# A change to a kernel

A Trainium2 kernel in raw Bass. Each change is traced through the code before it is run; then its result is given, and at the end why.

## The inputs

From the reference program:

~~~python
D_MODEL = 2048
BATCH = 1
SEQ = 256
DEPTH = 1
MIX_WIDTH = D_MODEL
ATTN_HEAD_DIM = 64
ATTN_WIDTH = MIX_WIDTH // 2
ATTN_HEADS = ATTN_WIDTH // ATTN_HEAD_DIM
DILATION_PATTERNS = ((128, 1), (512, 4), (2048, 16))
QBLK = 128
GLA_WIDTH = MIX_WIDTH - ATTN_WIDTH
GLA_HEADS = 4
GLA_KEY_WIDTH = GLA_WIDTH // 2
GLA_HEAD_DK = GLA_KEY_WIDTH // GLA_HEADS
GLA_HEAD_DV = GLA_WIDTH // GLA_HEADS
GLA_GATE_RANK = 16
GLA_GATE_TAU = 16.0
GLA_CHUNK = 64
FFN_HIDDEN = -(-(8 * D_MODEL) // (3 * 256)) * 256
REL_BUCKETS = 32
REL_MAX_DISTANCE = 1024
NORM_EPS = 1e-6
IN_SIZES = (ATTN_WIDTH, ATTN_WIDTH, ATTN_WIDTH,
            GLA_KEY_WIDTH, GLA_KEY_WIDTH, GLA_WIDTH, GLA_WIDTH, 2 * GLA_GATE_RANK)
IN_WIDTH = 3 * ATTN_WIDTH + 2 * GLA_KEY_WIDTH + 2 * GLA_WIDTH + 2 * GLA_GATE_RANK
RET_HEADS = 4
RET_QK_DIM = 64
RET_V_DIM = 128
RET_WIDTH = RET_HEADS * RET_V_DIM
RET_CHUNK = 128
RET_COLS = 2 * RET_HEADS * RET_QK_DIM + 2 * RET_WIDTH
RWKV_HEADS = 8
RWKV_A_RANK = 96
def setup_inputs(seed=0):
    out = dict(first_inputs(seed))
    for name, value in second_inputs(seed + 1).items():
        if name != "x":
            out[name + "_2"] = value
    return out
def setup_inputs(seed=0):
    import zlib
    import numpy as np
    out = dict(_drawn_inputs(seed))
    spreads = {}
    factors = {'attn_norm_w': 2.85,
     'gla_gate_b_fwd': 4.306,
     'gla_gate_b_bwd': 4.354,
     'gla_norm_w': 6.629,
     'ffn_norm_w': 3.98,
     'rwkv_w_up_2': 64.0,
     'rwkv_a0_2': 8.0,
     'rwkv_k_k_2': 200.0,
     'rwkv_k_a_2': 8.0,
     'rwkv_ln_w_2': 64.0,
     'rwkv_ln_b_2': 200.0,
     'ffn_conv_b_2': 31.779,
     'norm_mix_2': 4.142,
     'norm_ffn_2': 12.69}
    for name, (base, spread) in spreads.items():
        noise = np.random.default_rng([zlib.crc32(name.encode()), seed]).standard_normal(out[name].shape)
        drawn = base * np.exp(spread * noise) if base else spread * noise
        out[name] = __import__('jax').numpy.asarray(drawn.astype(out[name].dtype))
    for name, factor in factors.items():
        out[name] = (out[name] * factor).astype(out[name].dtype)
    return out
~~~

## The kernel

This version passes the check below. Parts that the changes do not touch are left out, as marked.

~~~python
from contextlib import ExitStack
import math
import numpy as np
import concourse.bass as bass
from concourse import mybir
ALU = mybir.AluOpType
ACT = mybir.ActivationFunctionType
AX = mybir.AxisListType.X
F32 = mybir.dt.float32
R32 = mybir.dt.float32r
ds = bass.ds
P = 128
# ... lines 13 to 30 left out
GN_EPS = 64e-5
MH, MD = 8, 128
F2 = 5632
RCOLS = 2 * RH * RK + 2 * RH * RV
WCOLS = 3 * RWW + DRANK + ARANK + GGRANK
CH = 64
NCH = S // CH
LOADS = 4
UK, UN = 4, 512
UNIT = UK * UN // 2
SPLITS = 4
AHEAD = 3
LINE = 256
MOVED = ((64, 64, 64, 64), (192, 192, 192, 192))
OCT, HALF = P // 8, P // 2
COLS = {}
_n = 0
for _name, _w in (("attn_norm_w", 16), ("ffn_norm_w", 16), ("norm_mix_2", 16), ("norm_ffn_2", 16), ("c_2", 16),
# ... lines 49 to 55 stand in the diff
NCOLS = _n
def t5_bucket(rel):
    nb = BUCKETS // 2
    n = np.abs(rel)
    exact = nb // 2
    large = exact + (np.log(np.maximum(n, 1) / exact) / math.log(MAXDIST / exact) * (nb - exact)).astype(np.int64)
    return np.where(rel > 0, nb, 0) + np.where(n < exact, n, np.minimum(large, nb - 1))
def constants():
    i = np.arange(P)
# ... lines 65 to 71 stand in the diff
    b = 1
    while b < CH:
        near = r // (2 * b) == c // (2 * b)
        parts.append((f"lvlT{b}", near & (r % (2 * b) < b) & (c % (2 * b) >= b)))
        if b == 1:
            parts.append(("lvl1", near & (c % (2 * b) < b) & (r % (2 * b) >= b)))
        b *= 2
    tok = np.arange(S)
    off = tok[None, :] - tok[:, None]
    parts.append(("carry", np.broadcast_to(np.tile(tok % CH != 0, 4), (P, 4 * S))))
    far = np.arange(2 * S) - (S - 1)
    count = sum(((far % dil == 0) & (np.abs(far) <= win // 2)).astype(np.float64) for win, dil in PATTERNS)
    lnc = np.where(count > 0, np.log(np.maximum(count, 1)), -1e30)
    parts.append(("lncount", np.broadcast_to(lnc, (P, 2 * S))))
    g = np.log1p(-np.exp2(-5.0 - np.arange(RH)))
    d = tok[None, :] - i[:, None]
    ret = np.where(d[:, None, :] >= 0, np.exp(g[None, :, None] * np.maximum(d, 0)[:, None, :]), 0.0) * RK ** -0.5
    parts.append(("retdecay", ret.reshape(P, -1)))
    dist = np.where(off <= 0, -off, 1e34)
    parts.append(("distance", dist.reshape(ST, P, S).transpose(1, 0, 2).reshape(P, -1)))
    hot = np.zeros((P, 2 * S))
    m = np.arange(2 * S - 1)
    hot[t5_bucket(m - (S - 1)), m] = 1
    parts.append(("onehot", hot))
    at, n = {}, 0
    for name, a in parts:
        at[name] = (n, n + a.shape[1])
        n += a.shape[1]
    return np.concatenate([np.asarray(a, np.float32) for _, a in parts], axis=1), at
class Kit:
    def __init__(self, nc, ctx, ins, at):
        self.nc, self.ins, self.at = nc, ins, at
# ... lines 104 to 122 left out
        self.col = sb("col", [P, NCOLS])
# ... lines 124 to 147 left out
    def move(self, first, units):
        self.moved.append((first, first + units))
# ... lines 150 to 162 left out
    def sem(self, name):
        return self.nc.alloc_semaphore(name=name)
    def first_sem(self, name):
        self.first_sems.append(self.nc.alloc_semaphore(name=name))
# ... lines 167 to 178 left out
    def cols(self, name, k):
        return self.col[:, COLS[name] + k:COLS[name] + k + 1]
# ... lines 181 to 190 left out
def load(kit, sp, l, i, src, split=None):
    rows = src.shape[1]
# ... lines 193 to 195 left out
        half = src[:, h * rows // 2:(h + 1) * rows // 2, :] if rows > 1 else src[:, :, h * UNIT:(h + 1) * UNIT]
        sp.dma_start(raw_half(kit, 2 * l + h).rearrange("p (k n) -> p k n", k=half.shape[1]), half
                     ).then_inc(kit.weights_in[(2 * l + h) % (2 * LOADS)], 16)
def block_src(w, u, col):
    return w[u * UK * P:(u + 1) * UK * P, ds(col, UN)].rearrange("(k p) n -> p k n", p=P)
def load_block(kit, sp, l, i, w, col):
    for u in range(4):
        load(kit, sp, l + u, i, block_src(w, u, col))
# ... lines 204 to 207 left out
def wait_raw(kit, act, m, i=0):
    act.wait_ge(kit.weights_in[m % (2 * LOADS)], 16 * (m // (2 * LOADS) + 1) + 32 * i)
def split_hi(kit, act, n, i, m=None):
# ... lines 211 to 216 left out
def split_lo(kit, dve, n, i, m=None):
    dve.wait_ge(kit.w_hi, n + 1 + 16 * i)
    raw = raw_half(kit, n if m is None else m)
    hi, lo = kit.slots(n, i)
    kit.nc.vector.tensor_tensor(lo, raw, hi.bitcast(F32), ALU.subtract).then_inc(kit.w_lo, 1)
def multiply_block(kit, pe, x, form, j, n0, i, use, mid=None):
# ... lines 223 to 259 left out
def bring_root(kit, col=33):
    kit.nc.scalar.activation(kit.stat[:, col:col + 1], kit.c("ones")[:, 0:1], ACT.Sqrt)
# ... lines 262 to 266 left out
        self.kit, self.weight, self.down, self.wide, self.out = kit, weight, down, wide, out
# ... lines 268 to 281 left out
        kit, stat = self.kit, self.kit.stat
# ... lines 283 to 286 left out
        kit, nc, stat = self.kit, self.kit.nc, self.kit.stat
# ... lines 288 to 300 left out
        kit, nc, stat = self.kit, self.kit.nc, self.kit.stat
# ... lines 302 to 308 left out
        kit, at = self.kit, self.kit.stat[:, 18 + t:19 + t]
# ... lines 310 to 315 left out
        self.kit.nc.scalar.activation(wide, wide, ACT.Copy, scale=self.kit.stat[:, 20 + t:21 + t]).then_inc(self.s_finals, 1)
# ... lines 317 to 328 left out
        self.store(sp, 0, 2 * UN, 4 * UN, x[:, 0, 2 * UN:4 * UN])
        for n, (a, b) in enumerate(self.LAST):
            sp.wait_ge(self.s_final, 2 + n)
            self.store(sp, 1, a, b, x[:, 1, a:b])
        sp.wait_ge(self.s_stored, 16 * 6)
def keep_busy(kit, count, bank=7, col=0):
    for _ in range(count):
        kit.nc.tensor.transpose(kit.ps[:, bank, col:col + P], kit.c("ident"), kit.c("ident"))
def spread(kit, out, col):
    return kit.nc.tensor.transpose(out, col.broadcast_to([P, P]), kit.c("ident"))
class Ada:
    def __init__(self, kit, w, acc):
        self.kit, self.w, self.acc = kit, w, acc
    def source(self, lead, j, s):
        w = self.kit.ins["w_ada_2"][0]
        if lead < 8:
            rows = w[ds(OCT * (16 * lead + s) + 16 * OCT * j, OCT), 0:16 * UN]
        elif lead < 10:
# ... lines 347 to 353 stand in the diff
            sp.wait_ge(kit.ada_acc, 2 * (a - 1) + 16 * j)
        for s in (2 * m, 2 * m + 1):
            sp.dma_start(self.w[:, m % 2, s % 2, :], self.source(lead, j, s)).then_inc(kit.ada_w[s % 4], 16)
    def scalar(self, lead, s):
        name, first = ("c_oct", 0) if lead < 8 else ("c_half", 8) if lead < 10 else ("c_2", lead)
        return self.kit.cols(name, 16 * (lead - first) + s)
    def product(self, dve, lead, j, s, acc=None, prior=None, c=None):
        nc, kit = self.kit.nc, self.kit
        m, k = s // 2, s % 2
        acc = self.acc if acc is None else acc
        dve.wait_ge(kit.ada_w[s % 4], 64 * lead + 64 * j + 16 * (s // 4 + 1))
        w, c = self.w[:, m % 2, k, :], self.scalar(lead, s) if c is None else c
        if s == 0 and lead in (0, 8, 10, 11):
            step = nc.vector.tensor_scalar(acc, w, c, None, ALU.mult)
        else:
            dve.wait_ge(kit.ada_acc, 16 * lead + s + 16 * j)
            step = nc.vector.scalar_tensor_tensor(acc, w, c, acc if prior is None else prior, ALU.mult, ALU.add)
        step.then_inc(kit.ada_acc, 1)
    def sums(self, pe, bank, mask, acc):
        kit, (a, b) = self.kit, self.kit.at[mask]
# ... lines 374 to 378 left out
    def summed(self, lead, bank, mask):
        kit, (a, b) = self.kit, self.kit.at[mask]
        n, first, bias = b - a, 8 * lead, COLS["b_ada_2"] + 8 * lead
        cols, add = (x.rearrange("p (g q) -> p q g", q=8) for x in (kit.modcols[:, first:first + 8 * n],
                                                                    kit.col[:, bias:bias + 8 * n]))
        return kit.nc.vector.tensor_tensor(cols, kit.ps[:, bank, 0:8 * n].rearrange("p (q g) -> p q g", g=n), add, ALU.add)
def backwards(ap):
    step, count = ap.ap[-1]
    return bass.AP(tensor=ap.tensor, offset=ap.offset + step * (count - 1), ap=[list(d) for d in ap.ap[:-1]]
                   + [[-step, count]])
class Part:
    def __init__(self, form, w, col, j, units, srcs, k0=0, width=UN, ends=(True, True)):
        self.form, self.w, self.col, self.j, self.units, self.srcs = form, w, col, j, units, srcs
        self.k0, self.width, self.ends = k0, width, ends
        self.spans = None
def multiply_part(kit, pe, part, n, u, x_hi, x_lo, begun=None, between=None):
# ... lines 395 to 397 left out
    for step in range(3 * per):
# ... lines 399 to 428 left out
def small_vectors(kit):
    ins = kit.ins
    names = list(COLS)
    width = {n: (COLS[names[i + 1]] if i + 1 < len(names) else NCOLS) - COLS[n] for i, n in enumerate(names)}
    mu = ins["rwkv_mu_2"]
    c3 = 3 * RWW
    def src(name):
        if name == "mu_rkv":
            return mu[0:1, 0:c3].rearrange("a (r f) -> (a r) f", f=P)
        if name == "mu_wg":
            return mu[0:1, c3 + DRANK + ARANK:WCOLS].rearrange("a (r f) -> (a r) f", f=P)
        if name == "rwkv_r_k_2":
            return ins[name].rearrange("a (r h) n -> (a r) (h n)", h=2)
        if name.startswith("conv_w"):
            j = int(name[-1])
            return ins["ffn_conv_w_2"][0, j:j + 1, :].rearrange("a (r f) -> (a r) f", f=P)
        if name == "conv_b":
            return ins["ffn_conv_b_2"].rearrange("a (r f) -> (a r) f", f=P)
# ... lines 447 to 453 stand in the diff
        for name in names_:
            w = width[name]
            if name in ("mu_wd", "mu_wa"):
# ... lines 457 to 463 stand in the diff
                of.append((at, at + w, 0, P, src(name)))
            at += w
        rows.append((of, at, COLS[names_[0]]))
    return rows
class FirstMixer:
    RSQ, RMEAN, RROOT, RSCALE, RSPREAD, ROUT = 6, 9, 10, 11, 12, 13
    PACK, BIAS = 9, 8
    GATES = 28, 33, 39, 45
    CODES = 27
    STACK = 19
    GLA = 78
    NORM = 96
    R2 = 132
    def __init__(self, kit, at, mem, ada):
        self.kit, self.mem, ins = kit, mem, kit.ins
        w_in, w_out = ins["w_in"][0], ins["w_out"][0]
        q0, k0, v0, gq0 = 0, AW, 2 * AW, 3 * AW
# ... lines 481 to 484 left out
        def add(name, form, col):
            p = Part(form, w_in, col, (len(parts) + 1) % 2, 8, [b(u, w_in, col) for u in range(4)])
            p.name = name
            parts.append(p)
# ... lines 489 to 494 left out
        parts.append(codes)
# ... lines 496 to 503 left out
        for half in range(2):
            for n in range(4):
# ... lines 506 to 508 left out
                parts.append(p)
        n, counts = 0, [0, 0]
        self.at = {}
# ... lines 512 to 519 left out
        kit.units = n
        kit.pairs = counts
        self.s_csilu, self.s_cwide = kit.first_sem("c_silu"), kit.first_sem("c_rows_repeated")
# ... lines 523 to 551 left out
            kit.first_sem("gla_" + n) for n in ("mean", "root", "normed", "turned", "out_hi", "out_lo"))
        self.s_g2T, self.s_g2hi, self.s_g2lo = (kit.first_sem("glu_" + n) for n in ("turned", "x_hi", "x_lo"))
        K = 1024
        a = at
        t = lambda name, off, shape, dt=F32: kit.at_byte(name, a + int(off * K), shape, dt)
        self.x_hi, self.x_lo = t("m1_x_hi", 0, [P, KT, S], R32), t("m1_x_lo", 16, [P, KT, S], R32)
        self.a_hi, self.a_lo = t("m1_a_hi", 32, [P, KT // 2, S], R32), t("m1_a_lo", 40, [P, KT // 2, S], R32)
        self.qkv = [(t("q0_T", 75, [P, 4, S]), t("k0_T", 79, [P, 4, S]), t("v0_rows", 83, [P, ST, UN])),
                    (t("q1_T", 48, [P, 4, S]), t("k1_T", 52, [P, 4, S]), t("v1_rows", 56, [P, ST, UN]))]
        self.hank = t("hankel", 60, [P, 3, 3 * P])
        self.L = t("logits", 65, [P, ST, S])
        self.E = t("expd", 67, [P, 2, ST, S])
        self.ET = t("probsT", 71, [P, 2, ST, S])
        self.gqk = t("gqk_T", 75, [P, 2, GH, S])
        self.krow = t("gla_krow", 75, [P, 2, ST, GH * GK])
        self.A, self.B = t("gla_A", 87, [P, 2, GH * S]), t("gla_B", 95, [P, 2, GH * S])
        self.R = t("token_scale", 112, [P, S])
        self.sc = t("attn_sc", 105, [P, 3, 4, ST])
# ... lines 570 to 576 stand in the diff
        self.lnrow = t("lncount_row", 90, [AH, 2 * S])
        self.junk, self.junk2 = t("squares_out", 95, [P, D]), t("squares_out_2", 110, [P, UN])
        self.x_hi2, self.x_lo2 = t("glu_x_hi", 48, [P, KT, S], R32), t("glu_x_lo", 64, [P, KT, S], R32)
        self.ada = ada
        x = kit.x_at
        self.G = kit.at_byte("gla_G", x, [P, 2, GH * S])
        self.gv = kit.at_byte("gv_rows", x + 8 * K, [P, ST, GH * GV])
        self.gw_raw = t("gate_w_raw", 87, [P, 2, GH * GK])
        self.gw = kit.at_byte("gate_w", x + 8 * K, [P, 2, GH * GK], R32)
        self.glr = kit.at_byte("glr_T", x + 13 * K, [2 * GRANK, S])
        self.glr4 = kit.at_byte("glr_hi_lo", x + 12 * K, [P, S], R32)
        self.orow = t("gla_orow", 48, [P, ST, GH * GV])
        self.AT, self.tmp = t("gla_AT", 56, [P, ST, P]), t("gla_tmp", 57, [P, 2, ST, CH])
        self.states = t("gla_states", 59, [P, 2, 3, GV])
        self.gr = t("gr_rows", 65, [P, ST, GH * GV])
        self.k_end, self.k_in, self.q_in = self.B, self.A, self.G
        self.packs = small_vectors(kit)
    def head(self, tick):
# ... lines 595 to 601 left out
    def sync(self, sp):
        kit, ins, nc = self.kit, self.kit.ins, self.kit.nc
        ident, masks = kit.at["ident"], kit.at["incl"]
        sp.dma_start(kit.cst[:, ident[0]:ident[1]], kit.const_src("ident")).then_inc(self.s_ident, 16)
        (at, to, lo, hi, src), = self.packs[0][0]
        sp.dma_start(self.pack[at:to, 0, lo:hi], src).then_inc(self.s_pack, 16)
        srcs = [s for p in self.parts for s in p.srcs]
        for c in range(4):
            if c < 2:
                raw = kit.raw[:, c, :].rearrange("p (k n) -> p k n", k=UK)
                for h in range(2):
                    cols = slice(c * UN + h * UN // 2, c * UN + (h + 1) * UN // 2)
                    sp.dma_start(kit.x[:, :, cols], ins["x"][0, :, cols].rearrange("(t p) d -> p t d", p=P)
                                 ).then_inc((self.s_xhalf[c], self.s_x[c])[h], 16)
                    sp.dma_start(raw[:, 2 * h:2 * h + 2, :], srcs[c][:, 2 * h:2 * h + 2, :]
                                 ).then_inc(kit.weights_in[2 * c + h], 16)
            else:
                cols = slice(c * UN, (c + 1) * UN)
                sp.dma_start(kit.x[:, :, cols], ins["x"][0, :, cols].rearrange("(t p) d -> p t d", p=P)
                             ).then_inc(self.s_x[c], 16)
                load(kit, sp, c, 0, srcs[c])
        sp.dma_start(kit.cst[:, ident[1]:masks[0]], ins["consts"][:, ident[1]:masks[0]]).then_inc(self.s_rest, 16)
        sp.dma_start(self.table[:, :], ins["rel_bias_table"]).then_inc(self.s_tables, 16)
        sp.dma_start(self.onehot[:, :], kit.const_src("onehot")[0:BUCKETS, :]).then_inc(self.s_tables, 16)
# ... lines 626 to 633 stand in the diff
        for l in range(4, len(srcs)):
            if l == 6:
                sp.dma_start(kit.cst[:, masks[0]:kit.resident], ins["consts"][:, masks[0]:kit.resident]
                             ).then_inc(self.s_masks, 16)
            if l == 10:
                sp.wait_ge(self.s_browc, 1)
                sp.dma_start(bias, self.brow[:, :]).then_inc(self.s_bstored, 16)
            if l == 11:
                sp.wait_ge(self.s_zero, 3)
                for g in range(4):
                    for d, name in enumerate(("gla_gate_w_fwd", "gla_gate_w_bwd")):
                        a = (2 * g + d) * GRANK
                        sp.dma_start(self.gw_raw[a:a + GRANK, d, :], ins[name][0]).then_inc(self.s_gw, 16)
            for h, tick in enumerate(self.heads):
                if max(tick // 2 + 1, 12) == l:
                    if h == 0:
                        sp.wait_ge(self.s_bstored, 16)
# ... lines 651 to 666 left out
        kit = self.kit
# ... lines 668 to 681 left out
        kit, nc = self.kit, self.kit.nc
# ... lines 683 to 717 left out
                pe.wait_ge(self.s_wfirst, 1)
            else:
                pe.wait_ge(self.kit.w_hi, n + 1)
        elif m == 1:
            pe.wait_ge(self.s_xlo, 2 * n + kk + 1)
        else:
            pe.wait_ge(self.kit.w_lo, n + 1)
    def turn_two(self, pe, u):
        self.turn(pe, 2 * u)
        self.turn(pe, 2 * u + 1)
    def half_hi(self, act, c):
        wait_raw(self.kit, act, 2 * c)
        self.kit.nc.scalar.activation(self.kit.slots(2 * c)[0], raw_half(self.kit, 2 * c), ACT.Copy
                                      ).then_inc(self.kit.w_hi, 1)
    def turn_pack(self, pe, n):
        kit = self.kit
        if n:
# ... lines 735 to 742 stand in the diff
        for t in range(ST):
            ins = spread(self.kit, self.kit.ps[:, 7, t * P:(t + 1) * P], self.kit.stat[:, at + t:at + t + 1])
        return ins
    def tensor_side(self, pe, n):
        kit, nc, ps = self.kit, self.kit.nc, self.kit.ps
        if 2 <= n < 6:
            self.turn_two(pe, n + 2)
        if n == self.RSPREAD:
            pe.wait_ge(self.s_rest, 16)
            pe.wait_ge(self.s_r, 1)
            pe.wait_ge(self.s_browc, 1)
            self.spread_scale(40).then_inc(self.s_R, 1)
        if n == self.BIAS:
            pe.wait_ge(self.s_tables, 48)
            nc.tensor.matmul(ps[0:AH, 7, :], lhsT=self.table[:, :], rhs=self.onehot[:, :], start=True, stop=True
                             ).then_inc(self.s_brow, 1)
        if self.PACK <= n < self.PACK + len(self.packs) - 1:
            if n == self.PACK:
                pe.wait_ge(self.s_packs, 16 * sum(len(p[0]) for p in self.packs[1:]))
            self.turn_pack(pe, n - self.PACK + 1)
        if n == self.PACK + len(self.packs):
            pe.wait_ge(self.s_col, len(self.packs))
# ... lines 765 to 773 left out
        if n in self.GATES:
            step = self.GATES.index(n)
            d = step // 2
            if step == 0:
                pe.wait_ge(self.s_gwlo, 1)
                pe.wait_ge(self.s_codelo, 1)
                pe.wait_ge(self.s_col, len(self.packs))
# ... lines 781 to 789 left out
        step, odd = divmod(n - 70, 2)
# ... lines 791 to 819 left out
    def logits(self, pe, h):
        kit, nc, ps = self.kit, self.kit.nc, self.kit.ps
# ... lines 822 to 827 left out
        q, k, _ = self.qkv[h // 8]
# ... lines 829 to 836 left out
        kit, nc, ps = self.kit, self.kit.nc, self.kit.ps
# ... lines 838 to 846 left out
        kit, nc, ps = self.kit, self.kit.nc, self.kit.ps
# ... lines 848 to 863 left out
        bank, half = {(0, 0): (5, 0), (1, 1): (5, 1), (1, 0): (6, 0), (0, 1): (6, 1), (0, 2): (4, 0), (1, 2): (7, 0)}[d, n]
# ... lines 865 to 868 left out
        return self.kit.nc.tensor.matmul(self.update(d, n), lhsT=self.krow[pb:pb + CH, d, t, h * GK:(h + 1) * GK],
                                         rhs=self.gv[pb:pb + CH, t, h * GV:(h + 1) * GV], start=True, stop=True)
    def gla_products(self, pe, h):
        kit, nc, ps = self.kit, self.kit.nc, self.kit.ps
# ... lines 873 to 905 left out
        kit, nc, ps = self.kit, self.kit.nc, self.kit.ps
# ... lines 907 to 920 left out
        kit = self.kit
# ... lines 922 to 925 left out
        kit, nc = self.kit, self.kit.nc
# ... lines 927 to 931 left out
        hi, raw = kit.slots(0)[0], raw_half(kit, 0)
# ... lines 933 to 946 left out
    def scalar_side(self, act, n):
        kit, nc, ps = self.kit, self.kit.nc, self.kit.ps
# ... lines 949 to 957 left out
        if n == self.STACK:
            act.wait_ge(self.s_gw, 16 * 8)
            nc.scalar.activation(self.gw[:, :, :], self.gw_raw[:, :, :], ACT.Copy).then_inc(self.s_gwhi, 1)
        if n == self.CODES:
            self.wait_out(act, "codes")
            for g in (0, 2):
                step = nc.scalar.activation(self.glr4[2 * g * GRANK:2 * (g + 1) * GRANK, :], self.glr[:, :], ACT.Copy)
            step.then_inc(self.s_codehi, 1)
        if n == self.RROOT:
            act.wait_ge(self.s_mean, 1)
            nc.scalar.activation(stat[:, 18:20], stat[:, 18:20], ACT.Sqrt).then_inc(self.s_root, 1)
        if n == self.ROUT:
            act.wait_ge(self.s_R, 1)
            nc.scalar.activation(self.R[:, :], ps[:, 7, 0:S], ACT.Copy).then_inc(self.s_Rout, 1)
        if n == self.PACK + 3:
            act.wait_ge(self.s_col, 3)
            a = COLS["c_2"]
# ... lines 975 to 982 stand in the diff
        h = self.head(n - 2)
        if h is not None:
            if h >= 2:
                act.wait_ge(self.s_pT, h - 1)
            act.wait_ge(self.s_max, h + 1)
            for t in range(ST):
                nc.scalar.activation(self.E[:, h % 2, t, :], self.L[:, t, :], ACT.Exp, bias=self.sc[:, h % 3, 1, t:t + 1],
                                     accum_out=self.sc[:, h % 3, 2, t:t + 1]).then_inc(self.s_exp, 1)
        h = self.head(n - 5)
        if h is not None:
            act.wait_ge(self.s_pT, h + 1)
            if h >= 2:
                act.wait_ge(self.s_pv, h - 1)
            nc.scalar.activation(flat(self.ET[:, h % 2, :, :]), ps[:, 5, :], ACT.Copy).then_inc(self.s_pTc, 1)
        h = self.head(n - 8)
        if h is not None and h % 2:
            act.wait_ge(self.s_pv, h + 1)
# ... lines 1000 to 1030 left out
        if n == 67:
            nc.scalar.activation(flat(self.dec[:, :, :]), flat(self.last[:, :, :]), ACT.Exp, scale=G16
                                 ).then_inc(self.s_dec, 1)
        step, odd = divmod(n - 71, 2)
# ... lines 1035 to 1060 left out
    def rows_out(self, act, p):
        kit, nc = self.kit, self.kit.nc
        half = int(p.name[-1]) * UN
        act.wait_ge(kit.weights_used, p.start + p.units)
        act.wait_ge(self.s_r, 1)
        for t in range(ST):
# ... lines 1067 to 1075 left out
            step = nc.scalar.activation(out, src, ACT.Silu if p.name[:2] == "gr" else ACT.Copy, scale=r)
        step.then_inc(kit.pair_free[p.j], 1)
    def turn_lo(self, dve, k):
        kit = self.kit
# ... lines 1080 to 1083 left out
    def vector(self, dve):
        kit, nc = self.kit, self.kit.nc
        nc.vector.memset(self.pack[:, 2, :], 0.0).then_inc(self.s_zero, 2)
        for j in range(2):
            nc.vector.memset(kit.ps[:, 2 * j, 0:8], 0.0).then_inc(kit.pair_free[j], 1)
        self.pack_out(dve, 0)
        self.turn_lo(dve, 0)
        self.turn_lo(dve, 1)
        split_lo(kit, dve, 0, 0)
        self.turn_lo(dve, 2)
        self.turn_lo(dve, 3)
        split_lo(kit, dve, 1, 0)
        for n in range(-1, self.ticks):
            for k in (2 * n + 6, 2 * n + 7):
                if k < KT:
                    self.turn_lo(dve, k)
            split_lo(kit, dve, n + AHEAD, 0)
            if n >= 0:
                self.vector_side(dve, n)
# ... lines 1103 to 1112 stand in the diff
    def scaled_out(self, dve, p):
        kit, nc = self.kit, self.kit.nc
        dve.wait_ge(kit.weights_used, p.start + p.units)
        dve.wait_ge(self.s_Rout, 1)
        if p.form == "codes":
            nc.vector.tensor_tensor(self.glr[:, :], kit.ps[0:2 * GRANK, 2 * p.j, 0:S], self.R[0:2 * GRANK, :], ALU.mult
                                    ).then_inc(kit.pair_free[p.j], 1)
            return
        src = flat(kit.ps[:, 2 * p.j:2 * p.j + 2, :]).rearrange("p (m s) -> p m s", m=4)
        R = self.R[:, :].unsqueeze(1).broadcast_to([P, 4, S])
        if p.name[0] == "g":
            out = self.gqk[:, 0 if p.name == "gq" else 1, :, :]
        else:
            out = self.qkv[int(p.name[1])][0 if p.name[0] == "q" else 1][:, :, :]
        if p.name[0] == "q":
            step = nc.vector.scalar_tensor_tensor(backwards(out), src, AD ** -0.5, R, ALU.mult, ALU.mult)
        else:
            step = nc.vector.tensor_tensor(out, src, R, ALU.mult)
        step.then_inc(kit.pair_free[p.j], 1)
    def added_out(self, dve, p):
        kit, nc = self.kit, self.kit.nc
        dve.wait_ge(kit.weights_used, p.start + p.units)
        c = p.col // UN
        dve.wait_ge(self.s_x[c], 32)
        x = kit.x[:, :, p.col:p.col + UN]
        step = nc.vector.tensor_tensor(x, kit.ps[:, 2 * p.j:2 * p.j + 2, :], x, ALU.add)
        step.then_inc(kit.pair_free[p.j], 1)
    def vector_side(self, dve, n):
        kit, nc, ps, stat = self.kit, self.kit.nc, self.kit.ps, self.kit.stat
# ... lines 1142 to 1147 left out
        if self.PACK + 1 <= n < self.PACK + len(self.packs):
# ... lines 1149 to 1212 left out
        for half in range(2):
# ... lines 1214 to 1228 left out
        if 0 <= s < 16 and not odd:
            if s == 0:
                dve.wait_ge(self.s_csilu, 2)
            self.ada.product(dve, 0, 0, s)
    def scales(self, dve, at, count, done):
        kit, nc = self.kit, self.kit.nc
# ... lines 1235 to 1237 left out
        kit, nc, ps = self.kit, self.kit.nc, self.kit.ps
# ... lines 1239 to 1250 left out
    def gates(self, dve, n):
        kit, nc = self.kit, self.kit.nc
        A, B, G, last = self.A, self.B, self.G, self.last
        chunks = lambda t: t.rearrange("p (g c) -> p g c", c=GCH)
        lastb = lambda d: last[:, d, :].unsqueeze(2).broadcast_to([P, GH * NCH, GCH])
        for d in range(2):
# ... lines 1257 to 1266 left out
            if n == at + 4:
                dve.wait_ge(self.s_G, d + 1)
                kit.dve(nc.vector.tensor_copy(last[:, d, :], chunks(G[:, d, :])[:, :, GCH - 1]))
# ... lines 1270 to 1292 left out
    def masked(self, dve, h):
        kit, nc, ps = self.kit, self.kit.nc, self.kit.ps
# ... lines 1295 to 1299 left out
        for d, mask in enumerate(("chunk_incl", "anti")):
            for rows in (slice(0, CH), slice(CH, P)) if d else (slice(0, P),):
                step = nc.vector.tensor_tensor(
                    self.tmp[rows, d, :, :], ps[rows, 4, d * ST * CH:(d + 1) * ST * CH].rearrange("p (t c) -> p t c", t=ST),
                    (kit.c(mask)[rows, rows] if d else kit.c(mask)).unsqueeze(1).broadcast_to(
                        [rows.stop - rows.start, ST, CH]), ALU.mult)
        kit.dve(step)
        for rows in (slice(0, CH), slice(CH, P)):
# ... lines 1308 to 1315 left out
        kit, nc = self.kit, self.kit.nc
# ... lines 1317 to 1323 left out
        kit, nc = self.kit, self.kit.nc
# ... lines 1325 to 1341 left out
        kit, nc, stat = self.kit, self.kit.nc, self.kit.stat
# ... lines 1343 to 1362 left out
        kit, nc, stat = self.kit, self.kit.nc, self.kit.stat
# ... lines 1364 to 1381 left out
class Glu:
    def __init__(self, kit, mixer, ada, act_out, tmp, w_gate, w_up, head_next, c_turn):
        self.kit, self.mixer, self.ada, self.tmp, self.head_next = kit, mixer, ada, tmp, head_next
# ... lines 1385 to 1390 left out
        kit.units = self.first + 16 * self.turns
        kit.pairs = [u + self.turns for u in self.uses]
# ... lines 1393 to 1402 left out
    def sync(self, sp):
        kit, first = self.kit, self.first
        def body(i, j, half, _):
# ... lines 1406 to 1415 left out
    def tensor(self, pe):
        kit, mixer, first, uses = self.kit, self.mixer, self.first, self.uses
        x = mixer.x_hi2, mixer.x_lo2
        def body(i, j, _, summed):
# ... lines 1420 to 1436 left out
    def scalar(self, act):
        kit, first = self.kit, self.first
        def body(i, j, half, _):
            for s in range(16):
# ... lines 1441 to 1443 left out
                if s == 10:
                    act.wait_ge(kit.pair_free[0], self.uses[0] + 2 + i)
                    kit.nc.scalar.activation(self.tmp, self.tmp, ACT.Silu).then_inc(self.s_silu, 1)
# ... lines 1447 to 1449 left out
    def vector(self, dve):
        kit, nc, first, uses = self.kit, self.kit.nc, self.first, self.uses
        R = self.mixer.R[:, :].unsqueeze(1).broadcast_to([P, 4, S])
        by_token = lambda ap: ap.rearrange("p (m s) -> p m s", m=4)
        pair = lambda j: by_token(flat(kit.ps[:, 2 * j:2 * j + 2, :]))
        def body(i, j, half, summed):
            for s in range(16):
# ... lines 1457 to 1460 left out
                if half is not None and s % 2 == begun:
                    q = 8 * half + s // 2
                    if q == 0:
                        a = COLS["c_oct"] + 16 * self.lead
                        dve.wait_ge(kit.ada_acc, 16 * self.lead + 16 * j)
                        nc.vector.tensor_copy(self.c_turn[:, :], kit.col[:, ds(a + 16 * j, 16)]).then_inc(self.s_c, 1)
# ... lines 1467 to 1482 left out
class Down:
    def __init__(self, kit, w, w_tiles, actT, head_next, final_w, final_src, ring, gate=None, ada=None, accs=(),
                 weighted=None, ext=None):
        self.kit, self.w, self.w_tiles, self.actT, self.head_next = kit, w, w_tiles, actT, head_next
        self.final_w, self.final_src, self.gate, self.ada, self.accs = final_w, final_src, gate, ada, accs
        self.hi, self.lo = ring
        self.first, self.k_lo = kit.units, kit.act_splits
        kit.act_splits += w_tiles
        self.last = head_next is None
        if self.last:
# ... lines 1493 to 1495 left out
        kit.down_out += 4 if self.last else 3
# ... lines 1497 to 1506 left out
        kit.units = self.first + 2 * w_tiles
    ENDS = tuple((a, b, t) for t in range(ST) for a, b in ((0, 2 * UN), (2 * UN, 3 * UN), (3 * UN, 4 * UN)))
    def sums_of(self, n):
        if n > 4 and self.last:
# ... lines 1511 to 1527 left out
        at = 2 * self.w_tiles - 8
# ... lines 1529 to 1532 left out
        k, half = self.order(p)
# ... lines 1534 to 1536 left out
    def sync(self, sp):
        kit, first, w_tiles = self.kit, self.first, self.w_tiles
# ... lines 1539 to 1562 left out
        if not self.last:
# ... lines 1564 to 1566 left out
    def tensor(self, pe):
        kit, nc, first, w_tiles = self.kit, self.kit.nc, self.first, self.w_tiles
# ... lines 1569 to 1620 left out
        if self.last:
# ... lines 1622 to 1636 left out
        kit, n, m = self.kit, self.first + p, self.source(p)
# ... lines 1638 to 1646 left out
        kit, n = self.kit, self.first + 2 * self.w_tiles + u
# ... lines 1648 to 1651 left out
        kit, n, m = self.kit, self.first + p, self.source(p)
# ... lines 1653 to 1656 left out
        hi, lo = (w[:, x, :] for w in self.ext)
        dve.wait_ge(kit.w_hi, n + 1)
        kit.nc.vector.tensor_tensor(lo, raw_half(kit, m), hi.bitcast(F32), ALU.subtract).then_inc(kit.w_lo, 1)
    def ada_sums(self, pe):
        pe.wait_ge(self.kit.ada_acc, 128)
        self.ada.sums(pe, 0, "oct", self.accs[0])
    def ada_summed(self, dve):
        dve.wait_ge(self.kit.ada_sum, 1)
        self.ada.summed(0, 0, "oct").then_inc(self.kit.ada_out, 1)
# ... lines 1666 to 1675 left out
        kit, R = self.kit, len(self.hi)
# ... lines 1677 to 1681 left out
    def scalar(self, act):
        kit, nc, first, w_tiles = self.kit, self.kit.nc, self.first, self.w_tiles
# ... lines 1684 to 1697 left out
        for n in range(len(self.ENDS)):
            if not self.last and n in (3, 5):
# ... lines 1700 to 1708 left out
        kit, nc, at = self.kit, self.kit.nc, n
# ... lines 1710 to 1718 left out
    def vector(self, dve):
        kit, nc, first, w_tiles = self.kit, self.kit.nc, self.first, self.w_tiles
# ... lines 1721 to 1736 left out
        for p in self.tail():
            if p + AHEAD < 2 * w_tiles:
                unit(p, 0, True)
            if self.last and p == 2 * w_tiles - 6:
                self.add_begun(dve)
        for n in range(len(self.ENDS)):
            self.add(dve, n)
            if n == 4 and not self.last:
# ... lines 1745 to 1750 left out
        kit, nc, sums, x = self.kit, self.kit.nc, self.kit.ps[:, 7, :], self.kit.x[:, 1, 3 * UN:4 * UN]
# ... lines 1752 to 1755 left out
        kit, nc = self.kit, self.kit.nc
# ... lines 1757 to 1772 left out
class Turned:
    PIECES = (0, UN // 2), (UN // 2, UN), (UN, 2 * UN), (2 * UN, 3 * UN), (3 * UN, 4 * UN)
    def __init__(self, kit, rows, scaled, r, x_hi, x_lo, tmp, mod):
        self.kit, self.rows, self.scaled, self.r = kit, rows, scaled, r
        self.x_hi, self.x_lo, self.tmp, self.mod = x_hi, x_lo, tmp, mod
        self.before, self.pieces = KT * kit.turned, len(self.PIECES) * kit.turned
# ... lines 1779 to 1785 left out
        out, src, r = self.piece(n, 0)
        act.wait_ge(self.kit.s_recip0, self.turns)
        self.kit.nc.scalar.activation(out, src, ACT.Copy, scale=r).then_inc(self.kit.s_scaled[0], 1)
    def scale_early(self, act):
        kit = self.kit
# ... lines 1791 to 1794 left out
        out, src, r = self.piece(n, 1)
        dve.wait_ge(self.kit.s_recip, self.turns)
        self.kit.nc.vector.tensor_scalar(out, src, r, None, ALU.mult).then_inc(self.kit.s_scaled[1], 1)
    def turn(self, pe, k):
        kit = self.kit
        for n, (a, _) in enumerate(self.PIECES):
# ... lines 1801 to 1812 left out
        kit = self.kit
# ... lines 1814 to 1816 left out
        kit, nc, m = self.kit, self.kit.nc, self.mod
        act.wait_ge(kit.s_xT, self.before + k + 1)
        scale, shift = kit.modT[:, KT * m + k:KT * m + k + 1], kit.modcols[:, 3 * KT * m + k:3 * KT * m + k + 1]
        src = kit.ps[:, 4 + k % 4, 0:S]
# ... lines 1821 to 1824 left out
        kit, nc, m = self.kit, self.kit.nc, self.mod
# ... lines 1826 to 1842 left out
def multiply_tiles(kit, pe, part, n, u, x_hi, x_lo, begun=None):
# ... lines 1844 to 1846 left out
    for step in range(6):
# ... lines 1848 to 1869 left out
class SecondMixer:
# ... lines 1871 to 1877 left out
    def __init__(self, kit, base, y, down):
        self.kit, ins = kit, kit.ins
# ... lines 1880 to 1883 left out
        def add(name, form, col):
            p = Part(form, w2, col, (len(parts) + 1) % 2, 8, [block_src(w2, u, col) for u in range(4)])
            p.name = name
            parts.append(p)
# ... lines 1888 to 1895 left out
        for half in range(2):
# ... lines 1897 to 1899 left out
        for half, groups in enumerate(((2, 0), (3, 1))):
            for n in range(4):
                p = Part("rows", wo2, n * UN, (len(parts) + 1) % 2, 4, [block_src(wo2, u, n * UN) for u in groups])
                p.name = f"out{half}{n}"
                parts.append(p)
        n, counts = 0, list(kit.pairs)
        self.first = kit.units
        self.at = {}
# ... lines 1908 to 1915 left out
        kit.units = self.first + n
        kit.pairs = counts
# ... lines 1918 to 1991 left out
        self.rows = t("ret_rows", 104, [P, ST, RH * RV])
# ... lines 1993 to 1999 left out
        at = (41, 108, 104, 106, 24, 26, 28, 30)
# ... lines 2001 to 2157 left out
    def head_recip(self, dve, wide):
        kit, stat = self.kit, self.headstat[:, 1, :]
        kit.dve(kit.nc.vector.reciprocal(stat, stat))
        return kit.nc.vector.tensor_copy(wide[:, :].rearrange("p (h n) -> p h n", n=RWN),
                                         stat.unsqueeze(2).broadcast_to([P, ST * RWH, RWN]))
# ... lines 2163 to 2552 left out
    def mix_target(self, p, q):
        if p.name == "low":
            rows = p.spans[q][1] - p.spans[q][0]
            return slice(0, rows), self.lnew[0:rows, q, :], 12 + q, COLS["mu_wd"] + q
        out, at = {"r": (self.r, 0), "k": (self.k, 4), "v": (self.v, 8)}[p.name]
        return slice(0, P), out[:, q, :], at + q, COLS["mu_rkv"] + at + q
    def scalar_side(self, act, n):
# ... lines 2560 to 2563 left out
        if p is not None and not p.name.startswith("out"):
            act.wait_ge(kit.weights_used, self.first + p.start + p.units)
            src = ps[:, 2 * p.j:2 * p.j + 2, :]
            if p.name in ("low", "k", "r", "v"):
                if p.name == "low":
                    act.wait_ge(self.s_omu, 1)
                for q in range(4):
                    rows, out, keep, _ = self.mix_target(p, q)
# ... lines 2572 to 2574 left out
            elif p.name in ("rv", "rg"):
                out = self.rv if p.name == "rv" else self.rg
                nc.scalar.activation(out[:, :, :], src, ACT.Copy if p.name == "rv" else ACT.Silu
# ... lines 2578 to 2780 left out
    def vector_side(self, dve, n):
# ... lines 2782 to 2784 left out
        if n == 4:
            mu, wd = COLS["mu_rkv"], COLS["mu_wd"]
            nc.vector.tensor_scalar(self.omu[:, 0:12], kit.col[:, mu:mu + 12], -1.0, 1.0, ALU.mult, ALU.add)
            nc.vector.tensor_scalar(self.omu[:, 12:16], kit.col[:, wd:wd + 4], -1.0, 1.0, ALU.mult, ALU.add
# ... lines 2789 to 2797 left out
        if p is not None and p.name in ("low", "k", "r", "v"):
            i = ("low", "k", "r", "v").index(p.name)
            dve.wait_ge(self.s_mix, i + 1)
            for q in range(4):
                rows, out, _, mu = self.mix_target(p, q)
                step = nc.vector.scalar_tensor_tensor(out[:, 1:S], self.mix_source(p, q)[rows, 0:S - 1],
                                                      kit.col[rows, mu:mu + 1], out[:, 1:S], ALU.mult, ALU.add)
# ... lines 2805 to 2816 left out
    def added_out(self, dve, p):
# ... lines 2818 to 2821 left out
        dve.wait_ge(self.s_x[p.col // UN], 16)
        sums = kit.ps[:, 2 * p.j:2 * p.j + 2, :]
        x = kit.x[:, :, p.col:p.col + UN]
        g = self.row1[:, p.col:p.col + UN].unsqueeze(1).broadcast_to([P, ST, UN])
        kit.dve(nc.vector.tensor_tensor(sums, sums, g, ALU.mult))
        nc.vector.tensor_tensor(x, sums, x, ALU.add).then_inc(kit.pair_free[p.j], 1)
    def added_last(self, dve, t):
        kit, nc, p = self.kit, self.kit.nc, self.parts[-1]
        if t == 0:
            dve.wait_ge(self.s_half, 1)
            dve.wait_ge(self.s_x[p.col // UN], 16)
        else:
            dve.wait_ge(kit.weights_used, self.first + p.start + p.units)
        sums, x = kit.ps[:, 2 * p.j + t, :], kit.x[:, t, p.col:p.col + UN]
        kit.dve(nc.vector.tensor_tensor(sums, sums, self.row1[:, p.col:p.col + UN], ALU.mult))
# ... lines 2837 to 2897 left out
    def rwkv_solve(self, dve, n):
        kit, nc, ps = self.kit, self.kit.nc, self.kit.ps
        every = lambda ap: ap.rearrange("p g t (h c) -> p (g t h) c", c=CH)
        masks = lambda name: kit.c(name).unsqueeze(1).broadcast_to([P, 16, CH])
# ... lines 2902 to 2939 left out
        if step is not None:
# ... lines 2941 to 2946 left out
            nc.vector.tensor_tensor(heads(self.Off), heads(self.AT),
                                    kit.c(f"lvlT{2 << level}").unsqueeze(1).broadcast_to([P, 8, CH]), ALU.mult
                                    ).then_inc(self.s_off, 1)
    def rwkv_states(self, dve, n):
# ... lines 2951 to 2974 left out
        if c is not None:
            dve.wait_ge(self.s_pm, c + 1)
            pm = ps[:, 4, 0:4 * RWN]
            if c < NCH - 1:
# ... lines 2979 to 2983 left out
                nc.vector.tensor_tensor(self.M[:, :, :], self.M[:, :, :], self.endG[:, :, c:c + 1].broadcast_to([P, 4, RWN]),
# ... lines 2985 to 3084 left out
def modulation(kit, n, k0=0, k1=KT):
    scale, a = ((KT, COLS["norm_mix_2"]), (4 * KT, COLS["norm_ffn_2"]))[n]
    kit.dve(kit.nc.vector.scalar_tensor_tensor(kit.modT[:, KT * n + k0:KT * n + k1], kit.modcols[:, scale + k0:scale + k1],
                                               1.0, kit.col[:, a + k0:a + k1], ALU.add, ALU.mult))
class ConvGlu:
# ... lines 3090 to 3146 left out
    def sync(self, sp):
        kit, first, lead = self.kit, self.first, self.lead
        sp.dma_start(self.gate[:, :], kit.ins["b_ada_2"][:, 2 * UN * lead:2 * UN * (lead + 2)].partition_broadcast(P)
                     ).then_inc(self.s_gate, 16)
        def body(i):
            for m in range(8):
# ... lines 3153 to 3158 left out
                if m < 4 or not (isinstance(i, int) and i == self.turns - 1):
                    col = (0, F2 + UN)[m // 4] + UN * i
                    load(kit, sp, first // 2 + 4 + m, i, block_src(self.w, m % 4, col))
# ... lines 3162 to 3194 left out
    def scalar(self, act):
# ... lines 3196 to 3202 left out
        def body(i):
            for j in range(2):
                for u in range(8):
# ... lines 3206 to 3212 left out
                    if (j, u) == (1, 3):
                        act.wait_ge(kit.pair_free[0], uses[0] + 2 + i)
                        nc.scalar.activation(flat(y[:, 0, :, :]), flat(y[:, 0, :, :]), ACT.Silu).then_inc(self.s_silu, 1)
# ... lines 3216 to 3224 left out
    def vector(self, dve):
        kit, nc, ps, first, lead = self.kit, self.kit.nc, self.kit.ps, self.first, self.lead
        y, taps, FT, per = self.y, self.taps, F2 // P, 2 * 4 * 2
        c0 = COLS["conv_w0"]
        taps_all = kit.col[:, c0:c0 + 4 * 2 * FT].rearrange("p (j f) -> p j f", j=4)
# ... lines 3230 to 3296 left out
def program(nc, ins, at, out):
    with ExitStack() as ctx:
# ... lines 3299 to 3311 left out
        accs = [t(f"ada_acc_{n}", a, [P, 2 * UN])[:, :] for n, a in (("oct", 56), ("half", 60))]
# ... lines 3313 to 3330 left out
        with nc.Block() as block:
            @block.gpsimd
            def _(pool):
# ... lines 3334 to 3349 left out
            def _(pool):
                final.pool(pool)
            @block.sync
            def _(sp):
# ... lines 3354 to 3362 left out
            def _(pe):
# ... lines 3364 to 3371 left out
            def _(act):
# ... lines 3373 to 3381 left out
            def _(dve):
# ... lines 3383 to 3390 left out
INPUTS = ["x", "attn_norm_w", "w_in", "rel_bias_table", "gla_gate_w_fwd", "gla_gate_b_fwd", "gla_gate_w_bwd",
# ... lines 3392 to 3394 left out
          "ffn_conv_b_2", "w_ffn_down_2", "w_ada_2", "b_ada_2", "norm_mix_2", "norm_ffn_2", "norm_final_2"]
def kernel(**inputs):
# ... lines 3397 to 3401 left out
    for name in INPUTS + ["consts"]:
        a = np.ascontiguousarray(consts if name == "consts" else inputs[name])
# ... lines 3404 to 3408 left out
~~~

## The check

Each version is built for the chip and then run in the instruction-level simulator with its race detector on. The run must end, and the outputs must be finite and agree with the reference within bounds. A version can fail by a data race, a semaphore race, a deadlock, NaN or inf, wrong values, a read of memory that it has not written, or a refusal by the build. The simulator fills memory that was never written with NaN and refuses most reads of bytes that still belong to an earlier tile.

## Change 1, to the kernel above

~~~diff
--- before.py
+++ after.py
@@ -49,7 +49,7 @@
                   ("gla_norm_w", 8), ("mu_rkv", 12), ("rwkv_w0_2", 4), ("rwkv_a0_2", 4), ("rwkv_k_k_2", 4),
                   ("rwkv_k_a_2", 4), ("rwkv_r_k_2", 4), ("rwkv_ln_w_2", 4), ("rwkv_ln_b_2", 4),
                   ("gla_gate_b_fwd", 4), ("gla_gate_b_bwd", 4), ("mu_wd", 1), ("mu_wa", 1), ("mu_wg", 2),
-                  ("conv_w0", 88), ("conv_w1", 88), ("conv_w2", 88), ("conv_b", 88), ("b_ada_2", 96), ("c_half", 32),
+                  ("conv_w0", 88), ("conv_w1", 88), ("conv_w2", 88), ("conv_b", 88), ("c_half", 32), ("b_ada_2", 96),
                   ("c_oct", 128)):
     COLS[_name] = _n
     _n += _w
@@ -65,7 +65,7 @@
     r, c = i[:, None], i[None, :]
     same = (r // CH) == (c // CH)
     parts = [("ident", r == c), ("ones", np.ones((P, P))), ("headsum", same),
-             ("oct", r // OCT == np.arange(P // OCT)[None, :]), ("half", r // HALF == np.arange(P // HALF)[None, :]),
+             ("oct", r % 8 == np.arange(8)[None, :]), ("half", r % 2 == np.arange(2)[None, :]),
              ("incl", same & (r <= c)), ("anti", same & (r >= c))]
     r, c = i[:, None] % CH, np.arange(CH)[None, :]
     parts += [("chunk_ident", r == c), ("chunk_incl", r <= c), ("chunk_strict", r < c)]
@@ -347,7 +347,7 @@
             rows = w[HALF * (16 * (lead - 8) + s):HALF * (16 * (lead - 8) + s + 1), 16 * UN:20 * UN]
         else:
             rows = w[P * s:P * (s + 1), 2 * UN * lead:2 * UN * (lead + 1)]
-        return rows.rearrange("r (g n) -> g r n", n=2 * UN)
+        return rows.rearrange("r (g n) -> r g n", n=2 * UN)
     def load(self, sp, lead, j, m):
         kit, a = self.kit, 8 * lead + m
         if a >= 2:
@@ -447,7 +447,7 @@
         if name in ("c_half", "c_oct"):
             return ins["c_2"].rearrange("a (r f) -> (a r) f", f=HALF if name == "c_half" else OCT)
         return ins[name].rearrange("a (r f) -> (a r) f", f=P)
-    packs = [names[0:1], names[1:14], names[14:19], ["conv_w0"], ["conv_w1"], ["conv_w2"], ["conv_b"], ["b_ada_2", "c_half"], ["c_oct"]]
+    packs = [names[0:1], names[1:14], names[14:19], ["conv_w0"], ["conv_w1"], ["conv_w2"], ["conv_b"], ["c_half", "b_ada_2"], ["c_oct"]]
     rows = []
     for names_ in packs:
         at, of = 0, []
@@ -457,7 +457,7 @@
                 a = c3 + (DRANK if name == "mu_wa" else 0)
                 of.append((at, at + 1, 0, DRANK, mu[0:1, a:a + DRANK]))
             elif name == "c_half":
-                of += [(at, at + w, f, f + HALF, src(name)) for f in (0, HALF)]
+                of.append((at, at + w, 0, HALF, src(name)))
             elif name == "c_oct":
                 of.append((at, at + w, 0, OCT, src(name)))
             else:
@@ -570,7 +570,7 @@
         self.last = t("gla_last", 105.25, [P, 2, GH * NCH])
         self.dec = t("gla_dec", 105.5, [P, 2, GH * NCH])
         self.pack = t("pack", 106, [P, 8, P])
-        self.c_rows = t("c_rows", 105.75, [P, OCT])
+        self.c_rows, self.c_rows_2 = t("c_rows", 105.75, [P, OCT]), t("c_rows_2", 105.5, [P, HALF])
         self.brow = t("brow", 110, [AH, 2 * S])
         self.onehot = t("onehot", 87, [BUCKETS, 2 * S])
         self.table = t("bias_table", 89, [BUCKETS, AH])
@@ -626,8 +626,8 @@
         sp.dma_start(self.lnrow[:, :], kit.const_src("lncount")[0:AH, :]).then_inc(self.s_tables, 16)
         sp.wait_ge(self.s_zero, 2)
         for n in range(1, len(self.packs)):
-            tile = self.c_rows if n == len(self.packs) - 1 else self.pack[:, n, :]
             for at, to, lo, hi, src in self.packs[n][0]:
+                tile = {OCT: self.c_rows, HALF: self.c_rows_2}[hi] if hi in (OCT, HALF) else self.pack[:, n, :]
                 sp.dma_start(tile[at:to, lo:hi], src).then_inc(self.s_packs, 16)
         bias = self.mem["bias_dram"].ap()
         ada_loads = (52, 53, 56, 58, 60, 62, 64)
@@ -735,8 +735,8 @@
             pe.wait_ge(self.s_col, n)
         _, w, _ = self.packs[n]
         last = n == len(self.packs) - 1
-        if last:
-            pe.wait_ge(self.s_cwide, 1)
+        if n >= len(self.packs) - 2:
+            pe.wait_ge(self.s_cwide, 2)
         rows = self.pack[0:w, 0 if last else n, :]
         kit.nc.tensor.transpose(kit.ps[:, 6, 0:w], rows, kit.c("ident")[0:w, 0:w]).then_inc(self.s_packT, 1)
     def spread_scale(self, at):
@@ -975,8 +975,9 @@
             nc.scalar.activation(kit.col[:, a:a + KT], kit.col[:, a:a + KT], ACT.Silu).then_inc(self.s_csilu, 1)
         if n == self.PACK + len(self.packs):
             act.wait_ge(self.s_col, len(self.packs))
-            a, b = COLS["c_half"], COLS["c_oct"] + P
-            nc.scalar.activation(kit.col[:, a:b], kit.col[:, a:b], ACT.Silu).then_inc(self.s_csilu, 1)
+            for a, b in ((COLS["c_half"], COLS["b_ada_2"]), (COLS["c_oct"], NCOLS)):
+                step = nc.scalar.activation(kit.col[:, a:b], kit.col[:, a:b], ACT.Silu)
+            step.then_inc(self.s_csilu, 1)
         for p in self.parts:
             if p.form == "rows" and p.start + p.units == n and not p.name.startswith("out"):
                 self.rows_out(act, p)
@@ -1103,10 +1104,14 @@
                 self.glu_lo(dve, n)
     def pack_out(self, dve, n):
         _, w, at = self.packs[n]
-        if n == len(self.packs) - 2:
+        if n == len(self.packs) - 4:
             dve.wait_ge(self.s_packs, 16 * sum(len(p[0]) for p in self.packs[1:]))
-            self.kit.nc.vector.tensor_copy(self.pack[:, 0, :].rearrange("p (g r) -> p g r", r=OCT),
-                                           self.c_rows[:, :].unsqueeze(1).broadcast_to([P, P // OCT, OCT])
+            _, to, _, _, _ = self.packs[-2][0][0]
+            self.kit.nc.vector.tensor_copy(self.pack[:, 0, :].rearrange("p (r g) -> p r g", r=OCT),
+                                           self.c_rows[:, :].unsqueeze(2).broadcast_to([P, OCT, P // OCT])
+                                           ).then_inc(self.s_cwide, 1)
+            self.kit.nc.vector.tensor_copy(self.pack[0:to, len(self.packs) - 2, :].rearrange("p (r g) -> p r g", r=HALF),
+                                           self.c_rows_2[0:to, :].unsqueeze(2).broadcast_to([to, HALF, P // HALF])
                                            ).then_inc(self.s_cwide, 1)
         dve.wait_ge(self.s_packT, n + 1)
         self.kit.nc.vector.tensor_copy(self.kit.col[:, at:at + w], self.kit.ps[:, 6, 0:w]).then_inc(self.s_col, 1)
~~~

### Trace

1. The hunks in order.
 - `COLS`: `c_half` (32 columns) now precedes `b_ada_2` (96); `c_oct` stays last.
 - Constants: masks `oct` and `half` become `r % 8` and `r % 2`, widths still 8 and 2.
 - `Ada.source`: rearranged to `r g n` instead of `g r n`.
 - `packs[7]` becomes `["c_half", "b_ada_2"]`.
 - `c_half` has one row source instead of two.
 - A new tile `c_rows_2` at 105.5 K, `[P, 64]`.
 - `sync` picks the destination tile by `hi`.
 - `turn_pack` waits `s_cwide` 2 for packs 7 and 8.
 - The Silu is split in two activations with one increment.
 - `pack_out` makes both widening copies at n = 5, with two increments of `s_cwide`.

2. Column layout. `names_[0]` of pack 7 is `c_half`, so its rows land at `COLS["c_half"]`: 32 for `c_half`, then 96 for `b_ada_2`, w = 128, in the order of `COLS`. Widths come from neighbouring entries, so `c_half` = 32 and `b_ada_2` = 96 still hold. `names[1:14]` and `names[14:19]` lie before the swap. `summed` reads through `COLS["b_ada_2"]`, and `taps_all` starts at `conv_w0` and covers only the four conv entries. No printed reader assumes the old order except the Silu range, taken in step 8.

3. Do weight rows and scalars pair up for leads 0 to 7? The source is 16 rows by 8192 columns, viewed as `[16, 8, 1024]`; written to 128 partitions in element order, partition p holds row p // 8, group p % 8. The widened tile is `(r g)` with r = 16: element 8r + g of row k is `c_rows[k, r]`, which is c[16k + r]. After the transpose, partition p of column k holds c[16k + p // 8]. For s = 0 that pairs weight row p // 8 with c[p // 8]; for p = 127, row 15 with c[15], group 7. The mask `r % 8 == g` gathers exactly the partitions of group g. All three sides moved together.

4. The same for leads 8 and 9. `rows` is 64 by 2048, viewed `[64, 2, 1024]`: partition p holds row p // 2, group p % 2. `c_rows_2[k, f]` is c[64k + f], widened with r = 64, g = 2, so partition p of column k holds c[64k + p // 2]. `scalar` takes column 16 * (lead - 8) + s; the weight row base is 64 * (16 * (lead - 8) + s). Lead 9, s = 15 gives column 31 and row base 1984, ending at 2048. Mask `r % 2` fits. For leads 10 and 11, g = 1 and `[128, 1, 1024]` keeps row p on partition p. The element count is 131072 on both sides in every case, and each source run is at least 4096 bytes.

5. Does the new tile overlap a live one? `c_rows_2` is 64 * 4 = 256 bytes, 105.5 K to 105.75 K, ending where `c_rows` begins. `gla_last` is 2 * 16 * 4 = 128 bytes at 105.25 K; `attn_sc` is 96 bytes at 105 K; `pack` begins at 106 K. Of `FirstMixer`'s own tiles only `gla_dec` at 105.5 K shares bytes. It is written by ScalarE at n = 67, and ScalarE has by then passed `act.wait_ge(self.s_col, len(self.packs))` at n = 18, which follows the copy out of `c_rows_2` on VectorE. The reuse is ordered.

6. Which tile does each small DMA choose? `hi` is 16 for `c_oct` (to `c_rows`), 64 for `c_half` (to `c_rows_2`), 128 for most others. The exceptions are `mu_wd` and `mu_wa`, whose `hi` is a rank. For `mu_wa` too it is `DRANK`. Could `DRANK` be 64, sending `mu_wd` into `c_rows_2`? Its value is in a left-out line; nothing printed makes it 16 or 64, so no fault can be rested on it. It stays as a residual doubt. The DMA count falls by one, but both waits use `16 * sum(len(p[0]) ...)`, which falls with it. They demand the full total; by the Trainium skill's DMA page a lesser count could be filled by other transfers in flight on the same semaphore.

7. Do the widening copies run before their readers, over free bytes? PE calls `turn_pack(n - 9 + 1)`: pack 7 at tick 15, pack 8 at tick 16. The VectorE call inside `10 <= n < 18` is left out; the range has eight ticks for packs 1 to 8. At `len(self.packs) - 4` = 5 VectorE waits for all of `s_packs`, then writes `pack[:, 0, :]` and `pack[0:32, 7, :]`, raising `s_cwide` to 1 then 2, before its own wait for `s_packT` 6. `to` is 32, from `(0, 32, 0, 64, src)`.
 - Slot 0: `pack_out(0)` already waited for the transpose of pack 0, so the overwrite follows that read.
 - Slot 7: the DMA fills partitions 32 to 127, VectorE 0 to 31, all 128 columns (64 * 2). They are disjoint, and the transpose of 128 rows finds every byte written.
 - Cycle: PE for pack 7 needs `s_col` 7 and `s_cwide` 2; both come from `pack_out(5)` and `pack_out(6)`, which wait only for `s_packs` and the transposes of packs 5 and 6. Those transposes need no new wait, since `n >= 7` alone takes it. Nothing closes a loop.
 - Increments: both are on one VectorE queue, and every wait is for 2, the final total; no wait for 1 remains in printed code.
 Operands: each copy has one SBUF input starting at partition 0, a step-0 broadcast, and a plain SBUF output. Two adjacent copies share no bytes.

8. The Silu. The old range from `c_half` to the end of `c_oct` would now include `b_ada_2`; the new loop names `[c_half, b_ada_2)` and `[c_oct, NCOLS)`, 32 and 128 columns, leaving the biases raw. Only the second carries `s_csilu`. Does a reader of `c_half` have the first one covered? The Trainium skill's TensorE page gives ScalarE as strict FIFO, so the later activation's completion stands behind the earlier one on that engine; and `c_half` is first used at lead 8, long after lead 0 waited for `s_csilu` 2. The count stays 2: one from `c_2`, one here.

9. Mask readers. `sums` is mostly left out, but it takes its span from `kit.at[mask]`, and the contraction over partitions with a 0/1 mask is indifferent to which partitions form a group. Output column g keeps its meaning, so `(p (q g))` in `summed` is unchanged.

10. Weighing. Weights, scalars and masks change to one consistent interleave, addresses are disjoint while live, and waits match increments. The riskiest new access is the PE transpose of `pack[0:128, 7]`, whose first 32 partitions VectorE now writes; `pe.wait_ge(self.s_cwide, 2)` closes it. The remaining doubt is the tile chosen by `hi` should the hidden decay rank equal 64. The forecast is a pass.

Verdict before the run: it passes the check (chance of passing: 87 in 100).

### Result

The version passed the check. It also gave the right result on a Trainium2 chip.

## Why change 1 passed

A near version read memory that it had not written, or went out of bounds:

~~~text
RuntimeError: Attempt to read data for sbuf tensor col (id: 11) accessed memory that's partially uninitialized
~~~

From that version to this one (the hunks that bear on the fault; 3 others are left out):

~~~diff
--- before.py
+++ after.py
@@ -1106,10 +1107,10 @@
         if n == len(self.packs) - 4:
             dve.wait_ge(self.s_packs, 16 * sum(len(p[0]) for p in self.packs[1:]))
-            at = self.packs[-2][0][-1][0]
+            _, to, _, _, _ = self.packs[-2][0][0]
             self.kit.nc.vector.tensor_copy(self.pack[:, 0, :].rearrange("p (r g) -> p r g", r=OCT),
                                            self.c_rows[:, :].unsqueeze(2).broadcast_to([P, OCT, P // OCT])
                                            ).then_inc(self.s_cwide, 1)
-            self.kit.nc.vector.tensor_copy(self.pack[at:P, len(self.packs) - 2, :].rearrange("p (r g) -> p r g", r=HALF),
-                                           self.c_rows_2[at:P, :].unsqueeze(2).broadcast_to([P - at, HALF, P // HALF])
+            self.kit.nc.vector.tensor_copy(self.pack[0:to, len(self.packs) - 2, :].rearrange("p (r g) -> p r g", r=HALF),
+                                           self.c_rows_2[0:to, :].unsqueeze(2).broadcast_to([to, HALF, P // HALF])
                                            ).then_inc(self.s_cwide, 1)
         dve.wait_ge(self.s_packT, n + 1)
~~~

The change could most easily have broken in `pack_out`. It unpacks `_, w, at = self.packs[n]`, and its last line writes `self.kit.col[:, at:at + w]`. The new block, entered at n = 5, needs a row bound for the `c_half` copy. This version takes it as `_, to, _, _, _ = self.packs[-2][0][0]`, so `to` is 32 and `at` remains the column base.

The near version wrote `at = self.packs[-2][0][-1][0]`, reusing that name. There `b_ada_2` took 96 rows before `c_half`, so `at` became 96. Pack 5 is `conv_w2`, with w = 88 and columns 316 to 403. Its copy went to columns 96 to 183 instead, over other vectors, and columns 316 to 403 were never written. That matches the message: a read of `col` that is "partially uninitialized". The reader is likely the convolution's `taps_all`; the message does not name it.

The rule comes from the code (a Python rebinding lasts to the later use) and from the message. The remaining alignment is sound: weight partition p holds row p // 8 or p // 2, the scalars are widened as `(r g)`, and the masks are `r % 8` and `r % 2`. `wait_ge(self.s_cwide, 2)` puts both widening copies before their transposes.

The trace in hindsight. The forecast was right. Steps 3, 4 and 7 decided it: interleave, coverage of slot 7, and semaphore totals, all of which recount correctly.

Step 7 followed `pack_out(5)` but never checked that its final copy still used the column base `at`, the place where the near version failed; step 10 therefore named the transpose of slot 7 as the main risk.

Step 6's doubt, a hidden `DRANK` of 64 sending `mu_wd` into `c_rows_2`, is settled by the pass: that would lose `mu_wd` and collide with row 8 of `c_half`. Step 7 also rested on the left-out call inside the `PACK + 1` range, and step 9 on the left-out body of `sums`.

To carry over. When a block is inserted into a function that unpacked names earlier, check that it does not rebind one that a later line still uses, and confirm that the later write reaches its intended columns on that trip.
